# Software pipelining of the rope stage: each tile's squares, mean and power run one tile ahead of its rotation, on ACT, DVE and Pool

A Trainium2 kernel in raw Bass, reviewed for correctness before it was run.

## The reference

~~~python
import math
import jax, jax.numpy as jnp
from jax import lax
import numpy as np
D_MODEL = 1024
BATCH = 1
SEQ = 1024
DEPTH = 1
DEC_BATCH = 1
DEC_SEQ = 32
PAST_LEN = 512
CHUNK = 64
EPS = 1e-6
GLA_HEADS = 4
GLA_DK = D_MODEL // 8
GLA_DV = D_MODEL // 4
GLA_LOWRANK = 16
GLA_TAU = 16.0
GLA_BLOCK = 16
DIFF_HEADS = 8
DIFF_HD = D_MODEL // (2 * DIFF_HEADS)
DIFF_VD = 2 * DIFF_HD
ROPE_THETA = 10000.0
Q_BLOCK = 128
PEER_HEADS = 8
PEER_NKEYS = 128
PEER_NEXPERTS = PEER_NKEYS * PEER_NKEYS
PEER_DKEY = 256
PEER_TOPK = 16
PEER_BLOCK = 256
GLA_QK_W = GLA_HEADS * GLA_DK
GLA_V_W = GLA_HEADS * GLA_DV
DIFF_QK_W = DIFF_HEADS * 2 * DIFF_HD
DIFF_V_W = DIFF_HEADS * DIFF_VD
IN_SIZES = (GLA_QK_W, GLA_QK_W, GLA_V_W, GLA_V_W, GLA_LOWRANK, DIFF_QK_W, DIFF_QK_W, DIFF_V_W, 2 * D_MODEL)
IN_WIDTH = 2 * GLA_QK_W + 2 * GLA_V_W + GLA_LOWRANK + 2 * DIFF_QK_W + DIFF_V_W + 2 * D_MODEL
kernel_name = 'hybrid_gla_diffattn_peer_stream_step'
F32 = jnp.float32
def rmsnorm(x, gain):
    xf = x.astype(F32)
    y = xf * lax.rsqrt(jnp.mean(xf * xf, axis=-1, keepdims=True) + EPS)
    return (y * gain.astype(F32)).astype(x.dtype)
def modulate(x, gain, shift, scale):
    return rmsnorm(x, gain) * (1 + scale[:, None, :]) + shift[:, None, :]
def rope(x, pos):
    d = x.shape[-1]
    half = d // 2
    inv = ROPE_THETA ** (-jnp.arange(half, dtype=F32) / half)
    ang = pos.astype(F32)[:, None] * inv[None, :]
    ang = ang.reshape((1, ang.shape[0]) + (1,) * (x.ndim - 3) + (half,))
    cos, sin = jnp.cos(ang), jnp.sin(ang)
    xf = x.astype(F32)
    x1, x2 = xf[..., :half], xf[..., half:]
    return jnp.concatenate([x1 * cos - x2 * sin, x2 * cos + x1 * sin], axis=-1).astype(x.dtype)
def gla_recurrence(q, k, v, log_a, h0):
    B, L, H, _ = q.shape
    dv = v.shape[-1]
    n = L // GLA_BLOCK
    def blocks(t):
        return jnp.moveaxis(t.reshape(B, n, GLA_BLOCK, H, t.shape[-1]), 1, 0)
    causal = jnp.tril(jnp.ones((GLA_BLOCK, GLA_BLOCK), dtype=bool))
    def step(h, xs):
        qb, kb, vb, gb = xs
        b = jnp.cumsum(gb, axis=1)
        qe = qb * jnp.exp(b)
        ke = kb * jnp.exp(-b)
        a = jnp.where(causal, jnp.einsum('bthk,bshk->bhts', qe, ke), 0.0)
        o = jnp.einsum('bthk,bhkv->bthv', qe, h) + jnp.einsum('bhts,bshv->bthv', a, vb)
        b_last = b[:, -1]
        h = jnp.exp(b_last)[..., None] * h + jnp.einsum('bshk,bshv->bhkv', kb * jnp.exp(b_last[:, None] - b), vb)
        return h, o
    h, o = lax.scan(step, h0, (blocks(q), blocks(k), blocks(v), blocks(log_a)))
    o = jnp.moveaxis(o, 0, 1).reshape(B, L, H, dv)
    return o, h
def diff_attend(q1, q2, k1, k2, v, mask, lam):
    scale = DIFF_HD ** -0.5
    s1 = jnp.einsum('bqhd,bkhd->bhqk', q1, k1).astype(F32) * scale
    s2 = jnp.einsum('bqhd,bkhd->bhqk', q2, k2).astype(F32) * scale
    if mask is not None:
        s1 = jnp.where(mask, s1, -jnp.inf)
        s2 = jnp.where(mask, s2, -jnp.inf)
    p = jax.nn.softmax(s1, axis=-1) - lam * jax.nn.softmax(s2, axis=-1)
    return jnp.einsum('bhqk,bkhv->bqhv', p.astype(v.dtype), v)
def peer_ffn(x, w_pq, sub_keys1, sub_keys2, peer_u, peer_v):
    n = x.shape[0]
    pad = (-n) % PEER_BLOCK
    xb = jnp.pad(x, ((0, pad), (0, 0))).reshape(-1, PEER_BLOCK, D_MODEL)
    half = PEER_DKEY // 2
    def block(xt):
        q = (xt @ w_pq).reshape(PEER_BLOCK, PEER_HEADS, 2, half)
        s1 = jnp.einsum('thc,nc->thn', q[:, :, 0], sub_keys1)
        s2 = jnp.einsum('thc,nc->thn', q[:, :, 1], sub_keys2)
        v1, i1 = lax.top_k(s1, PEER_TOPK)
        v2, i2 = lax.top_k(s2, PEER_TOPK)
        cand = (v1[..., :, None] + v2[..., None, :]).reshape(PEER_BLOCK, PEER_HEADS, PEER_TOPK * PEER_TOPK)
        sc, ci = lax.top_k(cand, PEER_TOPK)
        e1 = jnp.take_along_axis(i1, ci // PEER_TOPK, axis=-1)
        e2 = jnp.take_along_axis(i2, ci % PEER_TOPK, axis=-1)
        idx = e1 * PEER_NKEYS + e2
        g = jax.nn.softmax(sc.astype(F32), axis=-1).astype(xt.dtype)
        act = jax.nn.gelu(jnp.einsum('td,thkd->thk', xt, peer_u[idx]), approximate=False)
        return jnp.einsum('thk,thkd->td', g * act, peer_v[idx])
    y = lax.map(block, xb)
    return y.reshape(-1, D_MODEL)[:n]
def trunk_layer(x, pos, c, past_k, past_v, gla_h0, lambda_init,
                norm1_gain, norm2_gain, w_mod, b_mod, w_in, w_alpha, b_alpha, gla_gain, w_gla_out,
                q_gain, k_gain, lam_q1, lam_k1, lam_q2, lam_k2, diff_gain, w_diff_out, w_out,
                w_pq, sub_keys1, sub_keys2, peer_u, peer_v):
    B, L, _ = x.shape
    mod = jax.nn.silu(c) @ w_mod + b_mod
    sh1, sc1, gt1, sh2, sc2, gt2 = jnp.split(mod, 6, axis=-1)
    h = modulate(x, norm1_gain, sh1, sc1)
    z = h @ w_in
    gq, gk, gv, gr, glr, dq, dk, dv, gates = jnp.split(z, np.cumsum(IN_SIZES)[:-1].tolist(), axis=-1)
    q = gq.reshape(B, L, GLA_HEADS, GLA_DK) * (GLA_DK ** -0.5)
    k = gk.reshape(B, L, GLA_HEADS, GLA_DK)
    v = gv.reshape(B, L, GLA_HEADS, GLA_DV)
    log_a = (jax.nn.log_sigmoid((glr @ w_alpha + b_alpha).astype(F32)) / GLA_TAU).reshape(B, L, GLA_HEADS, GLA_DK)
    pad = (-L) % GLA_BLOCK
    def prep(t):
        return jnp.pad(t.astype(F32), ((0, 0), (0, pad), (0, 0), (0, 0)))
    o_a, gla_state = gla_recurrence(prep(q), prep(k), prep(v), prep(log_a), gla_h0.astype(F32))
    o_a = o_a[:, :L].astype(x.dtype)
    o_a = rmsnorm(o_a, gla_gain) * jax.nn.silu(gr.reshape(B, L, GLA_HEADS, GLA_DV))
    y_a = o_a.reshape(B, L, GLA_V_W) @ w_gla_out
    qd = rope(rmsnorm(dq.reshape(B, L, DIFF_HEADS, 2, DIFF_HD), q_gain), pos)
    kd = rope(rmsnorm(dk.reshape(B, L, DIFF_HEADS, 2, DIFF_HD), k_gain), pos)
    k_rows = kd.reshape(B, L, DIFF_HEADS, 2 * DIFF_HD)
    v_rows = dv.reshape(B, L, DIFF_HEADS, DIFF_VD)
    lam = (jnp.exp(jnp.sum(lam_q1.astype(F32) * lam_k1.astype(F32)))
           - jnp.exp(jnp.sum(lam_q2.astype(F32) * lam_k2.astype(F32))) + lambda_init)
    q1, q2 = qd[..., 0, :], qd[..., 1, :]
    if past_k is None:
        k1, k2 = kd[..., 0, :], kd[..., 1, :]
        nq = L // Q_BLOCK
        def qblocks(t):
            return jnp.moveaxis(t.reshape((B, nq, Q_BLOCK) + t.shape[2:]), 1, 0)
        key_chunk = jnp.arange(L) // CHUNK
        def attend_block(args):
            q1b, q2b, qpos = args
            mask = (qpos[:, None] // CHUNK) >= key_chunk[None, :]
            return diff_attend(q1b, q2b, k1, k2, v_rows, mask, lam)
        o_b = lax.map(attend_block, (qblocks(q1), qblocks(q2), jnp.arange(L).reshape(nq, Q_BLOCK)))
        o_b = jnp.moveaxis(o_b, 0, 1).reshape(B, L, DIFF_HEADS, DIFF_VD)
    else:
        keys = jnp.concatenate([past_k.astype(k_rows.dtype), k_rows], axis=1)
        vals = jnp.concatenate([past_v.astype(v_rows.dtype), v_rows], axis=1)
        o_b = diff_attend(q1, q2, keys[..., :DIFF_HD], keys[..., DIFF_HD:], vals, None, lam)
    o_b = rmsnorm(o_b, diff_gain) * (1.0 - lambda_init)
    y_b = o_b.reshape(B, L, DIFF_V_W) @ w_diff_out
    g_a, g_b = jnp.split(gates, 2, axis=-1)
    mix = (jax.nn.sigmoid(g_a) * y_a + jax.nn.sigmoid(g_b) * y_b) @ w_out
    x = x + gt1[:, None, :] * mix
    h2 = modulate(x, norm2_gain, sh2, sc2)
    ff = peer_ffn(h2.reshape(B * L, D_MODEL), w_pq, sub_keys1, sub_keys2, peer_u, peer_v)
    x = x + gt2[:, None, :] * ff.reshape(B, L, D_MODEL)
    return x, k_rows, v_rows, gla_state.astype(x.dtype)
def setup_inputs(seed: int = 0) -> dict:
    key = jax.random.key(seed)
    ks = jax.random.split(key, 40)
    def nrm(k, shape, scale):
        return jax.random.normal(k, shape, F32) * scale
    def gain(k, shape):
        return 1.0 + 0.02 * jax.random.normal(k, shape, F32)
    D = D_MODEL
    return {
        'x_prompt': nrm(ks[0], (BATCH, SEQ, D), 1.0),
        'x_sample': nrm(ks[1], (DEC_BATCH, DEC_SEQ, D), 1.0),
        'c_prompt': nrm(ks[2], (BATCH, D), 1.0),
        'c_sample': nrm(ks[3], (DEC_BATCH, D), 1.0),
        'cache_k': nrm(ks[4], (DEPTH, DEC_BATCH, PAST_LEN, DIFF_HEADS, 2 * DIFF_HD), 1.0),
        'cache_v': nrm(ks[5], (DEPTH, DEC_BATCH, PAST_LEN, DIFF_HEADS, DIFF_VD), 1.0),
        'state_gla': nrm(ks[6], (DEPTH, DEC_BATCH, GLA_HEADS, GLA_DK, GLA_DV), GLA_DK ** -0.5),
        'norm1_gain': gain(ks[7], (DEPTH, D)),
        'norm2_gain': gain(ks[8], (DEPTH, D)),
        'w_mod': nrm(ks[9], (DEPTH, D, 6 * D), 0.5 * D ** -0.5),
        'b_mod': nrm(ks[10], (DEPTH, 6 * D), 0.01),
        'w_in': nrm(ks[11], (DEPTH, D, IN_WIDTH), D ** -0.5),
        'w_alpha': nrm(ks[12], (DEPTH, GLA_LOWRANK, GLA_QK_W), GLA_LOWRANK ** -0.5),
        'b_alpha': nrm(ks[13], (DEPTH, GLA_QK_W), 0.01),
        'gla_gain': gain(ks[14], (DEPTH, GLA_DV)),
        'w_gla_out': nrm(ks[15], (DEPTH, GLA_V_W, D), GLA_V_W ** -0.5),
        'q_gain': gain(ks[16], (DEPTH, 2, DIFF_HD)),
        'k_gain': gain(ks[17], (DEPTH, 2, DIFF_HD)),
        'lam_q1': nrm(ks[18], (DEPTH, DIFF_HD), 0.1),
        'lam_k1': nrm(ks[19], (DEPTH, DIFF_HD), 0.1),
        'lam_q2': nrm(ks[20], (DEPTH, DIFF_HD), 0.1),
        'lam_k2': nrm(ks[21], (DEPTH, DIFF_HD), 0.1),
        'diff_gain': gain(ks[22], (DEPTH, DIFF_VD)),
        'w_diff_out': nrm(ks[23], (DEPTH, DIFF_V_W, D), DIFF_V_W ** -0.5),
        'w_out': nrm(ks[24], (DEPTH, D, D), D ** -0.5),
        'w_pq': nrm(ks[25], (DEPTH, D, PEER_HEADS * PEER_DKEY), D ** -0.5),
        'sub_keys1': nrm(ks[26], (DEPTH, PEER_NKEYS, PEER_DKEY // 2), (PEER_DKEY // 2) ** -0.5),
        'sub_keys2': nrm(ks[27], (DEPTH, PEER_NKEYS, PEER_DKEY // 2), (PEER_DKEY // 2) ** -0.5),
        'peer_u': nrm(ks[28], (DEPTH, PEER_NEXPERTS, D), D ** -0.5),
        'peer_v': nrm(ks[29], (DEPTH, PEER_NEXPERTS, D), PEER_HEADS ** -0.5),
    }
def reference(x_prompt, x_sample, c_prompt, c_sample, cache_k, cache_v, state_gla,
              norm1_gain, norm2_gain, w_mod, b_mod, w_in, w_alpha, b_alpha, gla_gain, w_gla_out,
              q_gain, k_gain, lam_q1, lam_k1, lam_q2, lam_k2, diff_gain, w_diff_out, w_out,
              w_pq, sub_keys1, sub_keys2, peer_u, peer_v):
    pos_p = jnp.arange(x_prompt.shape[1])
    pos_s = cache_k.shape[2] + jnp.arange(x_sample.shape[1])
    h0_p = jnp.zeros((x_prompt.shape[0], GLA_HEADS, GLA_DK, GLA_DV), x_prompt.dtype)
    yp, ys = x_prompt, x_sample
    kp, vp, sp, ksm, vsm, ssm = [], [], [], [], [], []
    for l in range(DEPTH):
        lambda_init = 0.8 - 0.6 * math.exp(-0.3 * l)
        lw = (norm1_gain[l], norm2_gain[l], w_mod[l], b_mod[l], w_in[l], w_alpha[l], b_alpha[l],
              gla_gain[l], w_gla_out[l], q_gain[l], k_gain[l], lam_q1[l], lam_k1[l], lam_q2[l], lam_k2[l],
              diff_gain[l], w_diff_out[l], w_out[l], w_pq[l], sub_keys1[l], sub_keys2[l], peer_u[l], peer_v[l])
        yp, k_new, v_new, s_new = trunk_layer(yp, pos_p, c_prompt, None, None, h0_p, lambda_init, *lw)
        kp.append(k_new)
        vp.append(v_new)
        sp.append(s_new)
        ys, k_new, v_new, s_new = trunk_layer(ys, pos_s, c_sample, cache_k[l], cache_v[l], state_gla[l], lambda_init, *lw)
        ksm.append(k_new)
        vsm.append(v_new)
        ssm.append(s_new)
    return (yp, ys, jnp.stack(kp), jnp.stack(vp), jnp.stack(sp), jnp.stack(ksm), jnp.stack(vsm), jnp.stack(ssm))
_drawn_inputs = setup_inputs
def setup_inputs(seed=0):
    import zlib
    import numpy as np
    out = dict(_drawn_inputs(seed))
    spreads = {}
    factors = {'state_gla': 8.0,
     'norm2_gain': 6.621,
     'b_alpha': 8.0,
     'gla_gain': 8.0,
     'q_gain': 8.0,
     'k_gain': 2.888,
     'lam_q1': 3.174,
     'lam_q2': 8.0,
     'lam_k2': 6.517,
     'diff_gain': 8.0}
    for name, (base, spread) in spreads.items():
        noise = np.random.default_rng([zlib.crc32(name.encode()), seed]).standard_normal(out[name].shape)
        drawn = base * np.exp(spread * noise) if base else spread * noise
        out[name] = __import__('jax').numpy.asarray(drawn.astype(out[name].dtype))
    for name, factor in factors.items():
        out[name] = (out[name] * factor).astype(out[name].dtype)
    return out
~~~

## The kernel before

This version passed the check below.

Parts that the change does not touch are left out, as marked.

~~~python
import concourse.bass as bass
from concourse import mybir
from contextlib import ExitStack
F32 = mybir.dt.float32
U32 = mybir.dt.uint32
ACT = mybir.ActivationFunctionType
ALU = mybir.AluOpType
AX = mybir.AxisListType
D = 1024
P = 128
KC = D // P
SEQ, DEC = 1024, 32
PAST = 512
NT = SEQ // P
TILES = NT + 1
TOK = TILES * P
EPS = 1e-6
GH, GDK, GDV, GLR, GBLK = 4, 128, 256, 16, 16
GTAU = 16.0
DH, HD, VD = 8, 64, 128
LAM_INIT = 0.2
PH, NKEY, TOPK = 8, 128, 16
BANK = 512
GROUPS, GCOL = 3, TOK // 3
W_QK, W_GVR, W_GLR = 0, 2 * GH * GDK, 2 * GH * GDK + 2 * GH * GDV
W_D = W_GLR + GLR
W_GATE = W_D + 3 * D
SH1, SC1, GT1, SH2, SC2, GT2 = range(6)
ZV, ZR, ZQ, ZK, ZDV = range(5)
def hold(eng, passed, sem, value):
    if isinstance(value, int) and value <= 0:
        return
    eng.wait_ge(sem, value)
    eng.sem_inc(passed, 1)
def modulation(nc, sem, d):
    CH, RING = 6 * D // BANK, 3
    with ExitStack() as ctx:
        def sb(name, shape, dt=F32):
            return ctx.enter_context(nc.sbuf_tensor(name, shape, dt))
# ... lines 40 to 45 left out
        acc = ctx.enter_context(nc.psum_tensor("mod_acc", [2, 4, BANK], F32))
# ... lines 47 to 51 left out
        def _(sp):
            for s, c in enumerate((d["c_prompt"], d["c_sample"])):
                sp.dma_start(c_raw[:, s, :], c[0, :].rearrange("(p k) -> p k", k=KC)).then_inc(c_in, 16)
            sp.dma_start(bias[:], d["b_mod"].to_broadcast([2, 6 * D])).then_inc(small_in, 16)
            for n, g in enumerate(("norm1_gain", "norm2_gain")):
                sp.dma_start(gain[:, n, :], d[g].to_broadcast([2, D])).then_inc(small_in, 16)
            for c in range(CH):
                if c >= RING:
# ... lines 60 to 81 left out
        def _(dve):
            dve.wait_ge(small_in, 48)
            for c in range(CH):
                dve.wait_ge(chunk_done, c + 1)
                cols = slice(c * BANK, (c + 1) * BANK)
                nc.vector.tensor_tensor(rows[:, cols], acc[:, c % 4, :], bias[:, cols], ALU.add).then_inc(row_done, 1)
            dve.wait_ge(row_done, CH)
            for n, part in enumerate((SC1, SC2)):
                row = rows[:, part * D:(part + 1) * D]
                nc.vector.scalar_tensor_tensor(row, row, 1.0, gain[:, n, :], ALU.add, ALU.mult).then_inc(scaled, 1)
def norm_in(nc, sem, d, hT):
    with ExitStack() as ctx:
        def sb(name, shape, dt=F32):
            return ctx.enter_context(nc.sbuf_tensor(name, shape, dt))
# ... lines 96 to 101 left out
        tp = [ctx.enter_context(nc.psum_tensor(f"n1_tp{i}", [P, KC, P], F32)) for i in range(3)]
# ... lines 103 to 107 left out
        def _(sp):
            sp.dma_start(x[:, 0:NT, :], d["x_prompt"][0].rearrange("(t p) n -> p t n", p=P)).then_inc(x_in, 16)
            sp.wait_ge(pad_done, 1)
            sp.dma_start(x[0:DEC, NT, :], d["x_sample"][0]).then_inc(x_in, 16)
            sp.dma_start(ident[:], d["ident"]).then_inc(small_in, 16)
            for s in range(2):
# ... lines 114 to 116 left out
        def _(pool):
            nc.gpsimd.memset(x[:, NT, :], 0.0).then_inc(pad_done, 1)
            nc.gpsimd.memset(half[:], -0.5).then_inc(consts, 1)
            pool.wait_ge(consts, 1)
            pool.wait_ge(mean_ready, 1)
            nc.gpsimd.tensor_tensor(rstd[:], mse[:], half[:], ALU.pow).then_inc(rstd_ready, 1)
        @block.scalar
        def _(act):
            act.wait_ge(x_in, 32)
            for t in range(TILES):
                if t >= 2:
                    act.wait_ge(squared, t - 1)
                nc.scalar.activation(sq[:, t % 2, :], x[:, t, :], ACT.Square, scale=D ** -0.5,
                                     accum_out=ms[:, t:t + 1]).then_inc(squared, 1)
            with act.Fori(0, TILES // 3) as r:
                for u in range(3):
# ... lines 133 to 135 left out
        def _(dve):
            dve.wait_ge(squared, TILES)
            nc.vector.tensor_scalar(mse[:], ms[:], EPS, None, ALU.add).then_inc(mean_ready, 1)
            dve.wait_ge(rstd_ready, 1)
            dve.wait_ge(small_in, 48)
            def tile(t, u, s):
# ... lines 142 to 144 left out
                if t >= 3:
                    dve.wait_ge(turned, t - 2)
                nc.vector.tensor_tensor(h[u][:], xn[:, u, :], modb[:, s, 0, :], ALU.add).then_inc(h_ready, 1)
            for t in range(TILES):
                tile(t, t % 3, t // NT)
# ... lines 150 to 159 left out
def project(nc, sem, d, hT, qkT, laT):
    RING = 6
    U_T, U_L, U_A = 2 * GH * GROUPS, GROUPS, GH * GROUPS
    with ExitStack() as ctx:
        def sb(name, shape, dt=F32):
            return ctx.enter_context(nc.sbuf_tensor(name, shape, dt))
# ... lines 166 to 173 left out
        acc = [ctx.enter_context(nc.psum_tensor(f"pj_acc{i}", [P, BANK], F32)) for i in range(RING)]
# ... lines 175 to 182 left out
        UN = U0 + U_A
        PAIR = 2 * TILES
# ... lines 185 to 252 left out
        def _(act):
            act.sem_inc(freed, RING)
            act.sem_inc(staged, RING)
            def place(r, first, scale):
                for u in range(RING):
                    i, g = u // GROUPS, u % GROUPS
                    hold(act, passed, made, r * RING + (first * RING + u + 1))
                    dst = qkT[:, bass.ds(r * (2 * TOK) + (first * 2 + i) * TOK + g * GCOL, GCOL)]
                    nc.scalar.activation(dst, acc[u][:, 0:GCOL], ACT.Copy, scale=scale).then_inc(freed, 1)
            with act.Fori(0, GH // 2) as r:
                place(r, 0, GDK ** -0.5)
# ... lines 264 to 270 left out
            for u in range(U_A):
# ... lines 272 to 277 left out
                act.wait_ge(abs_done, u + 1)
                nc.scalar.activation(ex[:, b, :], ax[:, b, :], ACT.Exp, scale=-1.0).then_inc(exp_done, 1)
                act.wait_ge(exp_done, u + 1)
                nc.scalar.activation(lx[:, b, :], ex[:, b, :], ACT.Ln, bias=1.0).then_inc(ln_done, 1)
            def store(r, first, func):
                for u in range(PAIR):
                    hold(act, passed, made, r * PAIR + (UN + first * PAIR + u + 1))
# ... lines 285 to 291 left out
        def _(dve):
            dve.wait_ge(small_in, 48)
            for u in range(U_A):
                h, g, b = u // GROUPS, u % GROUPS, u % 2
                dve.wait_ge(ln_done, u + 1)
                nc.vector.tensor_scalar(mn[:, b, :], acc[(U0 + u) % RING][:, 0:GCOL], ba[:, h:h + 1], 0.0,
                                        ALU.add, ALU.min).then_inc(min_done, 1)
                dve.wait_ge(min_done, u + 1)
                nc.vector.tensor_tensor(mn[:, b, :], mn[:, b, :], lx[:, b, :], ALU.subtract).then_inc(sub_done, 1)
# ... lines 301 to 303 left out
def gla(nc, sem, d, hT, qkT, laT):
    UNITS, ROUND, STAGES = 6, 2 * TILES, 3
    NB = P // GBLK
    OFF = [GBLK * i * (i + 1) // 2 for i in range(NB + 1)]
    with ExitStack() as ctx:
        def sb(name, shape, dt=F32):
            return ctx.enter_context(nc.sbuf_tensor(name, shape, dt))
        def ps(name, shape):
            return ctx.enter_context(nc.psum_tensor(name, shape, F32))
# ... lines 313 to 346 left out
        def at(r, u, each, c):
            return r * (3 * each) + (u * each + c)
        def over_tiles(eng, tile):
            for u in range(3):
                tile(0, u, P)
# ... lines 352 to 360 left out
        def _(sp):
            sp.dma_start(ident[:], d["ident"]).then_inc(small_in, 16)
            sp.dma_start(causal[:], d["causal"]).then_inc(small_in, 16)
            sp.dma_start(gain[:], d["gla_gain"].to_broadcast([P, GDV])).then_inc(small_in, 16)
            sp.dma_start(state[1][:], d["state_gla"][0, 0].rearrange("h k v -> k h v")).then_inc(small_in, 16)
            def load(r, u):
# ... lines 367 to 394 left out
        def _(pool):
            for t in (cum, k_blk, state[0]):
                nc.gpsimd.memset(t[:], 0.0).then_inc(consts, 1)
            nc.gpsimd.memset(ones[:], 1.0).then_inc(consts, 1)
            nc.gpsimd.memset(half[:], -0.5).then_inc(consts, 1)
            def weights(r, c):
                cols = d["w_in"][0, :, bass.ds(r * (2 * BANK) + (W_D + c * BANK), BANK)]
# ... lines 402 to 405 left out
            def tile(r, u, n):
                hold(pool, passed, mean_ready, at(r, u, 1, 1))
                nc.gpsimd.tensor_tensor(rstd[0:n, :], mse[0:n, :], half[0:n, :], ALU.pow).then_inc(rstd_ready, 1)
                if u > 0 and not (isinstance(r, int) and r == 2):
                    hold(pool, passed, unit_made, r * ROUND + u * TILES)
# ... lines 411 to 413 left out
        def _(act):
# ... lines 415 to 421 left out
            def tile(r, u, n):
# ... lines 423 to 438 left out
                for h in range(GH):
                    nc.scalar.activation(sq[0:n, h, :], p_o[0:n, h, :], ACT.Square, scale=GDV ** -0.5,
                                         accum_out=ms[0:n, h:h + 1]).then_inc(squared, 1)
                evacuate(r, u, 4, UNITS)
                hold(act, passed, turned, at(r, u, 1, 1))
# ... lines 444 to 446 left out
        def _(dve):
# ... lines 448 to 450 left out
            def tile(r, u, n):
                nb = n // GBLK
                s = state[0 if n == P else 1]
                for h in range(GH):
                    nc.vector.tensor_tensor_scan(cum[:, h, 1:n + 1], ones[:, 0:n], laT[:, h, bass.ds(r * (3 * P) + u * P, n)],
                                                 0.0, ALU.mult, ALU.add).then_inc(scanned, 1)
                hold(dve, passed, scanned, at(r, u, GH, GH))
                for h in range(GH):
# ... lines 459 to 477 left out
                for h in range(GH):
                    nc.vector.scalar_tensor_tensor(s[:, h, :], s[:, h, :], e_cum[:, h, n - 1:n], p_kv[:, h, :],
                                                   ALU.mult, ALU.add).then_inc(state_ready, 1)
                hold(dve, passed, squared, at(r, u, GH, GH))
                nc.vector.tensor_scalar(mse[0:n, :], ms[0:n, :], EPS, None, ALU.add).then_inc(mean_ready, 1)
                hold(dve, passed, rstd_ready, at(r, u, 1, 1))
                for h in range(GH):
                    o = nc.vector.scalar_tensor_tensor(on[0:n, h * GDV:(h + 1) * GDV], p_o[0:n, h, :], rstd[0:n, h:h + 1],
                                                       gain[0:n, :], ALU.mult, ALU.mult)
                o.then_inc(normed, 1)
                hold(dve, passed, normed, at(r, u, 1, 1))
                nc.vector.tensor_tensor(on[0:n, :], on[0:n, :], gate[u][0:n, :], ALU.mult).then_inc(gated, 1)
# ... lines 490 to 518 left out
                    nc.tensor.matmul(p_o[0:n, h, :], attn[0:n, h, 0:n], v[u][0:n, h * GDV:(h + 1) * GDV], start=True, stop=False)
                    nc.tensor.matmul(p_o[0:n, h, :], q_cum[:, h, 0:n], s[:, h, :], start=False, stop=True).then_inc(out_made, 1)
                for h in range(GH):
                    hold(pe, passed, placed_k, at(r, u, GH, h + 1))
                    nc.tensor.matmul(p_kv[:, h, :], k_tok[0:n, h, :], v[u][0:n, h * GDV:(h + 1) * GDV],
                                     start=True, stop=True).then_inc(kv_made, 1)
                project(r, u, 4, UNITS)
                hold(pe, passed, gated, at(r, u, 1, 1))
                for k in range(KC):
                    tr = nc.tensor.transpose(p_t[:, k, 0:n], on[0:n, k * P:(k + 1) * P], ident[0:n, 0:n])
                tr.then_inc(turned, 1)
            over_tiles(pe, tile)
def rope(nc, sem, d):
    N = 2 * DH
    H = HD // 2
    with ExitStack() as ctx:
        def sb(name, shape, dt=F32):
            return ctx.enter_context(nc.sbuf_tensor(name, shape, dt))
        ident = sb("rp_ident", [P, P])
        gains = sb("rp_gains", [P, 2, 2 * HD])
        cs, sn = sb("rp_cos", [P, TILES, H]), sb("rp_sin", [P, TILES, H])
        x = [sb(f"rp_x{i}", [P, 2, D]) for i in range(2)]
        cache = [sb(f"rp_cache{i}", [P, D]) for i in range(2)]
        sq = sb("rp_sq", [P, 2, D])
        ms, mse, rstd, half = (sb("rp_" + n, [P, 2 * N]) for n in ("ms", "mse", "rstd", "half"))
        own, other = sb("rp_own", [P, 2, 2 * HD]), sb("rp_other", [P, 2, 2 * HD])
        xn, xa, xb = (sb("rp_" + n, [P, 2, D]) for n in ("xn", "xa", "xb"))
        y = sb("rp_y", [P, 2, D])
        tT = [sb(f"rp_tT{i}", [P, DH, P]) for i in range(2)]
        p_t = [ctx.enter_context(nc.psum_tensor(f"rp_p_t{i}", [P, DH, P], F32)) for i in range(2)]
        names = "small_in consts squared summed mean rstd normed tabled own other rotated turned placed passed"
        (small_in, consts, squared, summed, mean_ready, rstd_ready, normed, tabled, own_done, other_done, rotated,
         turned, placed, passed) = (sem("rp_" + n) for n in names.split())
        krow_out = sem("rp_krow_out", True)
        x_in = [sem(f"rp_x_in{i}") for i in range(2)]
        c_in = [sem(f"rp_c_in{i}") for i in range(2)]
        t_out = [sem(f"rp_t_out{i}") for i in range(2)]
        v_out = sem("rp_v_out")
        block = ctx.enter_context(nc.Block())
        def at(r, u, each, c):
            return r * (2 * each) + (u * each + c)
        def over_tiles(eng, tile):
            for u in range(2):
                tile(0, u, P)
            with eng.Fori(1, NT // 2) as r:
                for u in range(2):
                    tile(r, u, P)
            tile(NT // 2, 0, DEC)
        @block.sync
        def _(sp):
            sp.dma_start(ident[:], d["ident"]).then_inc(small_in, 16)
            for a, g in enumerate(("q_gain", "k_gain")):
                sp.dma_start(gains[:, a, :], d[g].rearrange("o a c -> o (a c)").to_broadcast([P, 2 * HD])).then_inc(small_in, 16)
            sp.dma_start(cs[:], d["rope_cos"].rearrange("(t p) c -> p t c", p=P)).then_inc(small_in, 16)
            sp.dma_start(sn[:], d["rope_sin"].rearrange("(t p) c -> p t c", p=P)).then_inc(small_in, 16)
            def load(r, u, n):
                hold(sp, passed, normed, at(r, u, 1, 1))
                rows = d["z"][bass.ds(r * (2 * P) + u * P, P), ZQ * D:(ZK + 1) * D]
                sp.dma_start(x[u][:], rows.rearrange("p (a n) -> p a n", a=2)).then_inc(x_in[u], 16)
            over_tiles(sp, load)
            z_v = d["z"][:, ZDV * D:(ZDV + 1) * D]
            sp.dma_start(d["v_prompt"][0, 0].rearrange("t h v -> t (h v)"), z_v[0:SEQ, :]).then_inc(v_out, 16)
            sp.dma_start(d["v_sample"][0, 0].rearrange("t h v -> t (h v)"), z_v[SEQ:SEQ + DEC, :]).then_inc(v_out, 16)
            for c in range(PAST // P):
                if c >= 2:
                    sp.wait_ge(turned, 2 + 2 * TILES + c - 1)
                sp.dma_start(cache[c % 2][:], d["cache_k"][0, 0, c * P:(c + 1) * P].rearrange("t h v -> t (h v)")).then_inc(c_in[c % 2], 16)
            sp.wait_ge(v_out, 32)
        @block.gpsimd
        def _(pool):
            nc.gpsimd.memset(half[:], -0.5).then_inc(consts, 1)
            pool.wait_ge(consts, 1)
            def tile(r, u, n):
                hold(pool, passed, mean_ready, at(r, u, 1, 1))
                nc.gpsimd.tensor_tensor(rstd[:], mse[:], half[:], ALU.pow).then_inc(rstd_ready, 1)
                hold(pool, passed, rotated, at(r, u, 1, 1))
                dst = (d["k_prompt"][0, 0, bass.ds(r * (2 * P) + u * P, P)] if n == P else d["k_sample"][0, 0])
                nc.gpsimd.dma_start(dst.rearrange("t h c -> t (h c)"), y[0:n, 1, :]).then_inc(krow_out, 16)
            over_tiles(pool, tile)
            pool.wait_ge(krow_out, 16 * TILES)
        @block.scalar
        def _(act):
            def place(r, u, j, cols, name):
                hold(act, passed, turned, at(r, u, 2, j + 3))
                hold(act, passed, t_out[j], at(r, u, 16, 0))
                nc.scalar.activation(tT[j][:], p_t[j][:], ACT.Copy).then_inc(placed, 1)
                hold(act, passed, placed, at(r, u, 2, j + 3))
                act.dma_start(d[name][:, :, cols].rearrange("h p t -> p h t"), tT[j][:]).then_inc(t_out[j], 16)
            def tile(r, u, n):
                hold(act, passed, x_in[u], r * 16 + 16)
                hold(act, passed, summed, at(r, u, 1, 1))
                nc.scalar.activation(sq[:], x[u][:], ACT.Square, scale=HD ** -0.5).then_inc(squared, 1)
                cols = bass.ds(r * (2 * P) + u * P, P)
                for j, name in enumerate(("qT", "kT")):
                    place(r, u, j, cols, name)
            over_tiles(act, tile)
            for c in range(PAST // P):
                j = c % 2
                n = 2 + 2 * TILES + c
                act.wait_ge(turned, n + 1)
                act.wait_ge(t_out[j], 16 * (TILES + c // 2))
                nc.scalar.activation(tT[j][:], p_t[j][:], ACT.Copy).then_inc(placed, 1)
                act.wait_ge(placed, n + 1)
                act.dma_start(d["kT"][:, :, TOK + c * P:TOK + (c + 1) * P].rearrange("h p t -> p h t"), tT[j][:]).then_inc(t_out[j], 16)
            for j in range(2):
                act.wait_ge(t_out[j], 16 * (TILES + PAST // P // 2))
        @block.vector
        def _(dve):
            dve.wait_ge(small_in, 80)
            dve.sem_inc(normed, 2)
            dve.sem_inc(summed, 1)
            def halves(ap):
                return ap.rearrange("p (m e c) -> p m e c", m=2, e=2)
            def tile(r, u, n):
                t = r * 2 + u
                c, s = cs[:, bass.ds(t, 1), :], sn[:, bass.ds(t, 1), :]
                c = cs[:].rearrange("p t c -> p (t c)")[:, bass.ds(r * (2 * H) + u * H, H)]
                s = sn[:].rearrange("p t c -> p (t c)")[:, bass.ds(r * (2 * H) + u * H, H)]
                c4 = c.unsqueeze(1).to_broadcast([P, 4, H])
                s2 = s.unsqueeze(1).to_broadcast([P, 2, H])
                hold(dve, passed, other_done, at(r, u, 1, 1))
                for a in range(2):
                    scale = (HD ** -0.5, 1.0)[a]
                    g = gains[:, a, :]
                    nc.vector.scalar_tensor_tensor(own[:, a, :].rearrange("p (m c) -> p m c", m=4),
                                                   g.rearrange("p (m c) -> p m c", m=4), scale, c4, ALU.mult, ALU.mult)
                    gh, oh = halves(g), halves(other[:, a, :])
                    nc.vector.scalar_tensor_tensor(oh[:, :, 0, :], gh[:, :, 1, :], -scale, s2, ALU.mult, ALU.mult)
                    w = nc.vector.scalar_tensor_tensor(oh[:, :, 1, :], gh[:, :, 0, :], scale, s2, ALU.mult, ALU.mult)
                w.then_inc(tabled, 1)
                hold(dve, passed, squared, at(r, u, 1, 1))
                nc.vector.tensor_reduce(ms[:], sq[:].rearrange("p a (g c) -> p (a g) c", c=HD), AX.X, ALU.add).then_inc(summed, 1)
                hold(dve, passed, summed, at(r, u, 1, 2))
                nc.vector.tensor_scalar(mse[:], ms[:], EPS, None, ALU.add).then_inc(mean_ready, 1)
                hold(dve, passed, rstd_ready, at(r, u, 1, 1))
                nc.vector.tensor_tensor(xn[:].rearrange("p a (g c) -> p (a g) c", c=HD), x[u][:].rearrange("p a (g c) -> p (a g) c", c=HD),
                                        rstd[:].unsqueeze(2).to_broadcast([P, 2 * N, HD]), ALU.mult).then_inc(normed, 1)
                hold(dve, passed, normed, at(r, u, 1, 3))
                for a in range(2):
                    o = own[:, a, :].unsqueeze(1).to_broadcast([P, DH, 2 * HD])
                    nc.vector.tensor_tensor(xa[:, a, :].rearrange("p (h c) -> p h c", h=DH), xn[:, a, :].rearrange("p (h c) -> p h c", h=DH), o, ALU.mult)
                    for e in range(2):
                        for m in range(2):
                            def part(ap, e):
                                return ap.rearrange("p (h m e c) -> p h m e c", h=DH, m=2, e=2)[:, :, m, e, :]
                            f = other[:, a, :].rearrange("p (m e c) -> p m e c", m=2, e=2)[:, m, e, :].unsqueeze(1).to_broadcast([P, DH, H])
                            b = nc.vector.tensor_tensor(part(xb[:, a, :], e), part(xn[:, a, :], 1 - e), f, ALU.mult)
                b.then_inc(other_done, 1)
                hold(dve, passed, other_done, at(r, u, 1, 2))
                hold(dve, passed, turned, at(r, u, 2, 2))
                hold(dve, passed, krow_out, at(r, u, 16, 0))
                nc.vector.tensor_tensor(y[:], xa[:], xb[:], ALU.add).then_inc(rotated, 1)
            dve.sem_inc(other_done, 1)
            dve.sem_inc(turned, 2)
            dve.sem_inc(placed, 2)
            over_tiles(dve, tile)
        @block.tensor
        def _(pe):
            pe.wait_ge(small_in, 80)
            def tile(r, u, n):
                hold(pe, passed, rotated, at(r, u, 1, 1))
                for j in range(2):
                    hold(pe, passed, placed, at(r, u, 2, j + 1))
                    for h in range(DH):
                        tr = nc.tensor.transpose(p_t[j][:, h, :], y[:, j, h * P:(h + 1) * P], ident[:])
                    tr.then_inc(turned, 1)
            over_tiles(pe, tile)
            for c in range(PAST // P):
                j = c % 2
                pe.wait_ge(c_in[j], 16 * (c // 2 + 1))
                pe.wait_ge(placed, 2 * TILES + c + 1)
                for h in range(DH):
                    tr = nc.tensor.transpose(p_t[j][:, h, :], cache[j][:, h * P:(h + 1) * P], ident[:])
                tr.then_inc(turned, 1)
def attend(nc, sem, d, obT, oaT):
    KEYS = TOK + PAST
    HALF = P // 2
    UNITS = []
    for i in range(NT):
        tiles = [(j * P, j, P) for j in range(i + 1)]
# ... lines 699 to 702 left out
    NU = len(UNITS)
    GRP = [(i, g) for i, (_, _, tiles, _) in enumerate(UNITS) for g in range(0, len(tiles), 4)]
    NG = len(GRP)
    assert NG % 2 == 0
    with ExitStack() as ctx:
        def sb(name, shape, dt=F32):
            return ctx.enter_context(nc.sbuf_tensor(name, shape, dt))
        def ps(name, shape):
            return ctx.enter_context(nc.psum_tensor(name, shape, F32))
# ... lines 712 to 741 left out
        def _(sp):
            sp.dma_start(ident[:], d["ident"]).then_inc(small_in, 16)
            for n, name in enumerate(("lam_q1", "lam_k1", "lam_q2", "lam_k2")):
                sp.dma_start(lamv[:, n, :], d[name].to_broadcast([P, HD])).then_inc(small_in, 16)
            sp.dma_start(gain[:], d["diff_gain"].to_broadcast([P, VD])).then_inc(small_in, 16)
            sp.dma_start(oaT[:], d["oaT"].rearrange("k p t -> p k t")).then_inc(oa_in, 16)
            with sp.Fori(0, DH // 2) as r:
# ... lines 749 to 758 left out
        def _(pool):
            nc.gpsimd.memset(half[:], -0.5).then_inc(consts, 1)
            for u in range(2):
                nc.gpsimd.memset(out[u][:, NT, :], 0.0).then_inc(consts, 1)
            pool.wait_ge(consts, 3)
            with pool.Fori(0, DH // 2) as r:
                for u in range(2):
                    hold(pool, passed, mean_ready, at(r, u, 1, 1))
                    nc.gpsimd.tensor_tensor(rstd[:], mse[:], half[:], ALU.pow).then_inc(rstd_ready, 1)
        @block.tensor
        def _(pe):
# ... lines 770 to 813 left out
        def _(act):
# ... lines 815 to 837 left out
            with act.Fori(0, DH // 2) as r:
                for u in range(2):
# ... lines 840 to 844 left out
                    hold(act, passed, out_read, at(r, u, NU, 2 + NU))
                    nc.scalar.activation(sq[:], out[u][:], ACT.Square, scale=VD ** -0.5).then_inc(squared, 1)
                    hold(act, passed, head_turned, at(r, u, 1, 1))
                    nc.scalar.activation(obT[:, bass.ds(r * (2 * TOK) + u * TOK, SEQ)], p_s[0][:], ACT.Copy)
# ... lines 849 to 851 left out
        def _(dve):
# ... lines 853 to 857 left out
            dve.wait_ge(lam_a, 1)
            nc.vector.tensor_reduce(lams[:], lamp[:], AX.X, ALU.add).then_inc(lam_a, 1)
            nc.vector.tensor_scalar(gain[:], gain[:], 1.0 - LAM_INIT, None, ALU.mult).then_inc(lam_a, 1)
            dve.wait_ge(lam_b, 1)
            nc.vector.tensor_tensor(nlam[:], lame[:, 1:2], lame[:, 0:1], ALU.subtract).then_inc(lam_c, 1)
            dve.wait_ge(lam_c, 1)
            nc.vector.tensor_scalar(nlam[:], nlam[:], -LAM_INIT, None, ALU.add).then_inc(lam_c, 1)
            dve.wait_ge(lam_c, 2)
            dve.wait_ge(consts, 3)
# ... lines 867 to 878 left out
            def combine(r, u, i):
# ... lines 880 to 887 left out
                nc.vector.scalar_tensor_tensor(mix[0:n, 0:nk], prob[1][0:n, 0:nk], ratio[0:n, b:b + 1], prob[0][0:n, 0:nk],
                                               ALU.mult, ALU.add).then_inc(mixed, 1)
            def read_out(r, u, i):
                n, b = UNITS[i][1], (u * NU + i) % 2
                G = max(G for G, (a, _) in enumerate(GRP) if a == i)
# ... lines 893 to 895 left out
            with dve.Fori(0, DH // 2) as r:
                for u in range(2):
# ... lines 898 to 903 left out
                    hold(dve, passed, squared, at(r, u, 1, 1))
                    nc.vector.tensor_reduce(ms[:], sq[:], AX.X, ALU.add).then_inc(summed, 1)
                    hold(dve, passed, summed, at(r, u, 1, 1))
                    nc.vector.tensor_scalar(mse[:], ms[:], EPS, None, ALU.add).then_inc(mean_ready, 1)
                    hold(dve, passed, rstd_ready, at(r, u, 1, 1))
                    nc.vector.tensor_tensor(sq[:], out[u][:], rstd[:].unsqueeze(2).to_broadcast([P, TILES, VD]),
                                            ALU.mult).then_inc(normed, 1)
                    hold(dve, passed, normed, at(r, u, 1, 1))
                    nc.vector.tensor_tensor(sq[:], sq[:], gain[:].unsqueeze(1).to_broadcast([P, TILES, VD]),
                                            ALU.mult).then_inc(gained, 1)
def merge(nc, sem, d, hT, oaT, obT):
    UNIT = 2 * GROUPS
    with ExitStack() as ctx:
        def sb(name, shape, dt=F32):
            return ctx.enter_context(nc.sbuf_tensor(name, shape, dt))
# ... lines 919 to 922 left out
        p = [[ctx.enter_context(nc.psum_tensor(f"mg_p{b}_{n}", [P, BANK], F32)) for n in range(4)] for b in range(2)]
# ... lines 924 to 963 left out
        def _(dve):
            dve.sem_inc(multiplied, 2)
            dve.sem_inc(summed, UNIT + 1 - GROUPS)
            def unit(r, u):
# ... lines 968 to 976 left out
                nc.vector.tensor_tensor(m[i][:, g * GCOL:(g + 1) * GCOL], prod[b][:, 0, :], prod[b][:, 1, :],
                                        ALU.add).then_inc(summed, 1)
            for u in range(UNIT):
                unit(0, u)
# ... lines 981 to 991 left out
def mix_out(nc, sem, d, h2T):
    with ExitStack() as ctx:
        def sb(name, shape, dt=F32):
            return ctx.enter_context(nc.sbuf_tensor(name, shape, dt))
# ... lines 996 to 1003 left out
        p_m = [ctx.enter_context(nc.psum_tensor(f"mo_pm{b}", [P, D], F32)) for b in range(2)]
        p_t = ctx.enter_context(nc.psum_tensor("mo_pt", [P, KC, P], F32))
# ... lines 1006 to 1011 left out
        def at(r, u, each, c):
            return r * (2 * each) + (u * each + c)
        def over_tiles(eng, tile):
            for u in range(2):
                tile(0, u, 0)
# ... lines 1017 to 1023 left out
        def _(sp):
# ... lines 1025 to 1029 left out
            def tile(r, u, s):
                hold(sp, passed, added, at(r, u, 1, -1))
                sp.dma_start(mt[u][:], d["mT"][:, :, cols(r, u)].rearrange("k p t -> p k t")).then_inc(t_in[u], 16)
                if s:
                    sp.wait_ge(consts, 3)
                    sp.dma_start(x[u][0:DEC, :], d["x_sample"][0]).then_inc(t_in[u], 16)
                else:
                    sp.dma_start(x[u][:], d["x_prompt"][0, cols(r, u)]).then_inc(t_in[u], 16)
            over_tiles(sp, tile)
        @block.gpsimd
        def _(pool):
            nc.gpsimd.memset(half[:], -0.5).then_inc(consts, 1)
            pool.wait_ge(consts, 1)
            def tile(r, u, s):
                hold(pool, passed, mean_ready, at(r, u, 1, 1))
                nc.gpsimd.tensor_tensor(rstd[:], mse[:], half[:], ALU.pow).then_inc(rstd_ready, 1)
                hold(pool, passed, shifted, at(r, u, 1, 1))
                nc.gpsimd.dma_start(d["x1"][cols(r, u), :], x1[u][:]).then_inc(x1_out[u], 16)
# ... lines 1048 to 1058 left out
        def _(pe):
            pe.wait_ge(small_in, 64)
            def tile(r, u, s):
# ... lines 1062 to 1067 left out
                mm.then_inc(made, 1)
            def turn(r, u, s):
                hold(pe, passed, shifted, at(r, u, 1, 1))
                hold(pe, passed, placed, at(r, u, 1, 0))
# ... lines 1072 to 1086 left out
        def _(act):
            def tile(r, u, s):
                hold(act, passed, added, at(r, u, 1, 1))
                nc.scalar.activation(sq[:], x1[u][:], ACT.Square, scale=D ** -0.5, accum_out=ms[:]).then_inc(squared, 1)
                hold(act, passed, turned, at(r, u, 1, 1))
                nc.scalar.activation(h2T[:, :, cols(r, u)], p_t[:], ACT.Copy).then_inc(placed, 1)
            over_tiles(act, tile)
        @block.vector
        def _(dve):
            dve.wait_ge(small_in, 64)
            def tile(r, u, s):
# ... lines 1098 to 1101 left out
                hold(dve, passed, x1_out[u], r * 32)
                nc.vector.tensor_tensor(x1[u][:], xm[:], x[u][:], ALU.add).then_inc(added, 1)
                hold(dve, passed, squared, at(r, u, 1, 1))
                nc.vector.tensor_scalar(mse[:], ms[:], EPS, None, ALU.add).then_inc(mean_ready, 1)
                hold(dve, passed, rstd_ready, at(r, u, 1, 1))
                nc.vector.scalar_tensor_tensor(xs[:], x1[u][:], rstd[:], rows[:, s, 2, :], ALU.mult, ALU.mult).then_inc(normed, 1)
                hold(dve, passed, normed, at(r, u, 1, 1))
                hold(dve, passed, turned, at(r, u, 1, -1))
                nc.vector.tensor_tensor(h2[u][:], xs[:], rows[:, s, 1, :], ALU.add).then_inc(shifted, 1)
            over_tiles(dve, tile)
def keys(nc, sem, d, h2T):
    UNIT = 2 * GROUPS
    with ExitStack() as ctx:
        def sb(name, shape, dt=F32):
            return ctx.enter_context(nc.sbuf_tensor(name, shape, dt))
# ... lines 1117 to 1121 left out
        p_q = [ctx.enter_context(nc.psum_tensor(f"ky_pq{g}", [P, BANK], F32)) for g in range(GROUPS)]
        p_s = [ctx.enter_context(nc.psum_tensor(f"ky_ps{g}", [P, GROUPS, NKEY], F32)) for g in range(TILES // 3)]
# ... lines 1124 to 1194 left out
def retrieve(nc, sem, d):
    SLOTS = PH * TOPK
    W, RING = 8, 16
    ROUNDS = SLOTS // RING
    FAR = -3.0e38
    SHARE = (1, 5, 9, 13)
    SEGMENTS = [(0, 2, True), (2, 3, False), (5, 3, True)]
    ON_DVE = sum(n * len(SHARE) for _, n, shared in SEGMENTS if shared)
    ON_PE = SLOTS - ON_DVE
    with ExitStack() as ctx:
        def sb(name, shape, dt=F32):
            return ctx.enter_context(nc.sbuf_tensor(name, shape, dt))
# ... lines 1207 to 1230 left out
        ffn = ctx.enter_context(nc.psum_tensor("rt_ffn", [P, D], F32))
# ... lines 1232 to 1239 left out
        def at(r, u, each, c):
            return r * (2 * each) + (u * each + c)
        def over_tiles(eng, tile):
            with eng.Fori(0, NT // 2) as r:
                for u in range(2):
# ... lines 1245 to 1355 left out
        def _(dve):
# ... lines 1357 to 1363 left out
            STEPS = 18
# ... lines 1365 to 1471 left out
SCRATCH = {"mod": (2, 6 * D), "z": (TOK, 5 * D), "qT": (DH, P, TOK), "kT": (DH, P, TOK + PAST), "oaT": (KC, P, TOK), "mT": (KC, P, TOK), "x1": (TOK, D), "h2": (TOK, D),
           "scores": (TOK, 2 * PH, NKEY)}
def trunk(nc, d):
    for name, shape in SCRATCH.items():
        if name not in d:
            d[name] = nc.dram_tensor("scratch_" + name, shape, F32, kind="Internal").ap()
    def stage(build, *args):
        with ExitStack() as ctx:
            used = []
            def sem(name, software_dma=False):
                if software_dma:
                    return nc.alloc_semaphore(name)
                used.append(ctx.enter_context(nc.semaphore(name)))
# ... lines 1485 to 1492 left out
    with ExitStack() as outer:
        hT = outer.enter_context(nc.sbuf_tensor("hT", [P, KC, TOK], F32))
        stage(norm_in, hT)
        with ExitStack() as inner:
            qkT = inner.enter_context(nc.sbuf_tensor("qkT", [P, 2 * GH * TOK], F32))
            laT = inner.enter_context(nc.sbuf_tensor("laT", [P, GH, TOK], F32))
# ... lines 1499 to 1501 left out
        oaT = outer.enter_context(nc.sbuf_tensor("oaT", [P, KC, TOK], F32))
        obT = outer.enter_context(nc.sbuf_tensor("obT", [P, DH * TOK], F32))
        stage(attend, obT, oaT)
        stage(merge, hT, oaT, obT)
    with ExitStack() as outer:
        h2T = outer.enter_context(nc.sbuf_tensor("h2T", [P, KC, TOK], F32))
# ... lines 1508 to 1522 left out
_OUTS = [("y_prompt", (1, SEQ, D)), ("y_sample", (1, DEC, D)),
         ("k_prompt", (1, 1, SEQ, DH, 2 * HD)), ("v_prompt", (1, 1, SEQ, DH, VD)), ("gla_prompt", (1, 1, GH, GDK, GDV)),
         ("k_sample", (1, 1, DEC, DH, 2 * HD)), ("v_sample", (1, 1, DEC, DH, VD)), ("gla_sample", (1, 1, GH, GDK, GDV))]
def kernel(**inputs):
# ... lines 1527 to 1530 left out
    for name, a in _inputs(inputs).items():
        arrays["in_" + name] = a
        d[name] = nc.dram_tensor("in_" + name, a.shape, mybir.dt.from_np(a.dtype), kind="ExternalInput").ap()
    for name, shape in _OUTS:
        d[name] = nc.dram_tensor("out_" + name, shape, F32, kind="ExternalOutput").ap()
# ... lines 1536 to 1539 left out
~~~

## The change

The rope stage normalises and rotates the q and k rows of nine tiles, and each tile used to wait through the whole ACT square, DVE mean, Pool power chain before it could be rotated. The change splits each engine's work into a front half (square, mean or power) and a back half (place, rotate or store). A helper `ahead` issues the front of tile t+1 before the back of tile t, so the statistics chain overlaps the rotation. `rstd` becomes a pair of buffers chosen by tile parity, and `mse` gets a wait on `rstd_ready` before it is rewritten.

~~~diff
--- before.py
+++ after.py
@@ -539,9 +539,10 @@
         cs, sn = sb("rp_cos", [P, TILES, H]), sb("rp_sin", [P, TILES, H])
         x = [sb(f"rp_x{i}", [P, 2, D]) for i in range(2)]
         cache = [sb(f"rp_cache{i}", [P, D]) for i in range(2)]
         sq = sb("rp_sq", [P, 2, D])
-        ms, mse, rstd, half = (sb("rp_" + n, [P, 2 * N]) for n in ("ms", "mse", "rstd", "half"))
+        ms, mse, half = (sb("rp_" + n, [P, 2 * N]) for n in ("ms", "mse", "half"))
+        rstd = [sb(f"rp_rstd{u}", [P, 2 * N]) for u in range(2)]
         own, other = sb("rp_own", [P, 2, 2 * HD]), sb("rp_other", [P, 2, 2 * HD])
         xn, xa, xb = (sb("rp_" + n, [P, 2, D]) for n in ("xn", "xa", "xb"))
         y = sb("rp_y", [P, 2, D])
         tT = [sb(f"rp_tT{i}", [P, DH, P]) for i in range(2)]
@@ -563,8 +564,19 @@
             with eng.Fori(1, NT // 2) as r:
                 for u in range(2):
                     tile(r, u, P)
             tile(NT // 2, 0, DEC)
+        def ahead(eng, front, back):
+            def turn(r, u):
+                front(r, u + 1)
+                back(r, u, P)
+            front(0, 0)
+            turn(0, 0)
+            turn(0, 1)
+            with eng.Fori(1, NT // 2) as r:
+                turn(r, 0)
+                turn(r, 1)
+            back(NT // 2, 0, DEC)
         @block.sync
         def _(sp):
             sp.dma_start(ident[:], d["ident"]).then_inc(small_in, 16)
             for a, g in enumerate(("q_gain", "k_gain")):
@@ -587,15 +599,16 @@
         @block.gpsimd
         def _(pool):
             nc.gpsimd.memset(half[:], -0.5).then_inc(consts, 1)
             pool.wait_ge(consts, 1)
-            def tile(r, u, n):
+            def power(r, u):
                 hold(pool, passed, mean_ready, at(r, u, 1, 1))
-                nc.gpsimd.tensor_tensor(rstd[:], mse[:], half[:], ALU.pow).then_inc(rstd_ready, 1)
+                nc.gpsimd.tensor_tensor(rstd[u % 2][:], mse[:], half[:], ALU.pow).then_inc(rstd_ready, 1)
+            def store(r, u, n):
                 hold(pool, passed, rotated, at(r, u, 1, 1))
                 dst = (d["k_prompt"][0, 0, bass.ds(r * (2 * P) + u * P, P)] if n == P else d["k_sample"][0, 0])
                 nc.gpsimd.dma_start(dst.rearrange("t h c -> t (h c)"), y[0:n, 1, :]).then_inc(krow_out, 16)
-            over_tiles(pool, tile)
+            ahead(pool, power, store)
             pool.wait_ge(krow_out, 16 * TILES)
         @block.scalar
         def _(act):
             def place(r, u, j, cols, name):
@@ -603,16 +616,17 @@
                 hold(act, passed, t_out[j], at(r, u, 16, 0))
                 nc.scalar.activation(tT[j][:], p_t[j][:], ACT.Copy).then_inc(placed, 1)
                 hold(act, passed, placed, at(r, u, 2, j + 3))
                 act.dma_start(d[name][:, :, cols].rearrange("h p t -> p h t"), tT[j][:]).then_inc(t_out[j], 16)
+            def square(r, u):
+                hold(act, passed, x_in[u % 2], r * 16 + 16 * (1 + u // 2))
+                hold(act, passed, summed, at(r, u, 1, 1))
+                nc.scalar.activation(sq[:], x[u % 2][:], ACT.Square, scale=HD ** -0.5).then_inc(squared, 1)
             def tile(r, u, n):
-                hold(act, passed, x_in[u], r * 16 + 16)
-                hold(act, passed, summed, at(r, u, 1, 1))
-                nc.scalar.activation(sq[:], x[u][:], ACT.Square, scale=HD ** -0.5).then_inc(squared, 1)
                 cols = bass.ds(r * (2 * P) + u * P, P)
                 for j, name in enumerate(("qT", "kT")):
                     place(r, u, j, cols, name)
-            over_tiles(act, tile)
+            ahead(act, square, tile)
             for c in range(PAST // P):
                 j = c % 2
                 n = 2 + 2 * TILES + c
                 act.wait_ge(turned, n + 1)
@@ -628,11 +642,15 @@
             dve.sem_inc(normed, 2)
             dve.sem_inc(summed, 1)
             def halves(ap):
                 return ap.rearrange("p (m e c) -> p m e c", m=2, e=2)
+            def mean(r, u):
+                hold(dve, passed, squared, at(r, u, 1, 1))
+                nc.vector.tensor_reduce(ms[:], sq[:].rearrange("p a (g c) -> p (a g) c", c=HD), AX.X, ALU.add).then_inc(summed, 1)
+                hold(dve, passed, summed, at(r, u, 1, 2))
+                hold(dve, passed, rstd_ready, at(r, u, 1, 0))
+                nc.vector.tensor_scalar(mse[:], ms[:], EPS, None, ALU.add).then_inc(mean_ready, 1)
             def tile(r, u, n):
-                t = r * 2 + u
-                c, s = cs[:, bass.ds(t, 1), :], sn[:, bass.ds(t, 1), :]
                 c = cs[:].rearrange("p t c -> p (t c)")[:, bass.ds(r * (2 * H) + u * H, H)]
                 s = sn[:].rearrange("p t c -> p (t c)")[:, bass.ds(r * (2 * H) + u * H, H)]
                 c4 = c.unsqueeze(1).to_broadcast([P, 4, H])
                 s2 = s.unsqueeze(1).to_broadcast([P, 2, H])
@@ -645,15 +663,11 @@
                     gh, oh = halves(g), halves(other[:, a, :])
                     nc.vector.scalar_tensor_tensor(oh[:, :, 0, :], gh[:, :, 1, :], -scale, s2, ALU.mult, ALU.mult)
                     w = nc.vector.scalar_tensor_tensor(oh[:, :, 1, :], gh[:, :, 0, :], scale, s2, ALU.mult, ALU.mult)
                 w.then_inc(tabled, 1)
-                hold(dve, passed, squared, at(r, u, 1, 1))
-                nc.vector.tensor_reduce(ms[:], sq[:].rearrange("p a (g c) -> p (a g) c", c=HD), AX.X, ALU.add).then_inc(summed, 1)
-                hold(dve, passed, summed, at(r, u, 1, 2))
-                nc.vector.tensor_scalar(mse[:], ms[:], EPS, None, ALU.add).then_inc(mean_ready, 1)
                 hold(dve, passed, rstd_ready, at(r, u, 1, 1))
                 nc.vector.tensor_tensor(xn[:].rearrange("p a (g c) -> p (a g) c", c=HD), x[u][:].rearrange("p a (g c) -> p (a g) c", c=HD),
-                                        rstd[:].unsqueeze(2).to_broadcast([P, 2 * N, HD]), ALU.mult).then_inc(normed, 1)
+                                        rstd[u][:].unsqueeze(2).to_broadcast([P, 2 * N, HD]), ALU.mult).then_inc(normed, 1)
                 hold(dve, passed, normed, at(r, u, 1, 3))
                 for a in range(2):
                     o = own[:, a, :].unsqueeze(1).to_broadcast([P, DH, 2 * HD])
                     nc.vector.tensor_tensor(xa[:, a, :].rearrange("p (h c) -> p h c", h=DH), xn[:, a, :].rearrange("p (h c) -> p h c", h=DH), o, ALU.mult)
@@ -670,9 +684,9 @@
                 nc.vector.tensor_tensor(y[:], xa[:], xb[:], ALU.add).then_inc(rotated, 1)
             dve.sem_inc(other_done, 1)
             dve.sem_inc(turned, 2)
             dve.sem_inc(placed, 2)
-            over_tiles(dve, tile)
+            ahead(dve, mean, tile)
         @block.tensor
         def _(pe):
             pe.wait_ge(small_in, 80)
             def tile(r, u, n):
~~~

## The check

The check is the build for the chip, then a run in the instruction-level simulator with its race detector on. The run must end, and the outputs must be finite and agree with the reference within bounds. The ways it can end:

A. it passes
B. a data race: two accesses to the same memory (SBUF, PSUM or DRAM) that nothing orders, a PSUM bank conflict among them
C. a semaphore race: a wait that different increments can meet, or an increment or clear that is not ordered with a wait and can change what the wait sees
D. deadlock or hang: instructions wait on each other for ever, whether the build finds the cycle, the simulator stops, or the run times out
E. NaN or inf turns up in an output or on the way
F. wrong values: finite, but they differ from the reference by more than the check allows
G. a read of memory that was never written or still holds another tile's data, or an access out of bounds
H. the build refuses the kernel: no space, an operand or instruction that the hardware rules do not allow, or a check of the builder such as low-precision accumulation
I. the chip stops the program with an error

## The review, before the run

Write t = 2r+u, so that `at(r, u, each, c)` is t·each+c. `ahead` issues front 0, front 1, back 0, front 2, back 1, and so on. The loop over r = 1..3 covers fronts 3..8 and backs 2..7, and `back(NT // 2, 0, DEC)` is back 8. That is nine of each. The call with u = 2 is valid in `at`.

**Checked and found safe**
- `x_in`: `r * 16 + 16 * (1 + u // 2)` gives 16 for t=0, 32 for t=2 and 16r+32 for t=2r+2. `x[u % 2]` matches. Load t waits `normed` ≥ t+1, which is xn(t-2) done, so one DMA is in flight per semaphore.
- `sq`: square(t) waits `summed` ≥ t+1. With the initial 1, this means reduce(t-1) is done.
- `mse`: ts(t), the `tensor_scalar` of mean(t), waits `rstd_ready` ≥ t, so Pool has finished reading the previous value. The value 0 at t=0 is skipped.
- `rstd[u % 2]`: power(t+2) waits `mean_ready` ≥ t+3. That increment comes from mean(t+2), which follows back(t), where xn(t) was waited for through `normed`.
- `y`: the add still waits `turned` ≥ 2t+2 and `krow_out` ≥ 16t. Pool issues store(t-1) after power(t) and before power(t+1).
- `xa`, `xb`, `own`, `other`: the `normed` and `other_done` waits still cover the previous tile.
- Deadlock: mean(t+1) needs square(t+1). That needs load(t+1), hence xn(t-1), and ACT's tile(t-1), hence the add of back(t-1). Both precede mean(t+1) on DVE. back(t) needs power(t) and store(t-1), and neither depends on back(t). There is no cycle.
- Numerics, shapes and space: the operations are unchanged, the added buffer is 128 bytes per partition, and the removed `c, s` lines were dead.

**The doubtful place: `ms`**
`ms` is still one buffer, and only DVE touches it. Before the change, each tile waited `rstd_ready` after reading `ms`. Pool could raise that only after `mean_ready`, so ts(t) was finished before reduce(t+1).

In steady state the new order is still covered. ts(t+1) precedes xn(t) in DVE order, and back(t) waits for xn(t) through `hold(dve, passed, normed, at(r, u, 1, 3))` before reduce(t+2).

The prologue has no back between its first two means. DVE runs reduce(0), ts(0), reduce(1), ts(1). Between ts(0), which reads `ms`, and reduce(1), which writes it, the only wait is `squared` ≥ 2. That comes from square(1), which waited `summed` ≥ 2, which is reduce(0). Nothing in this chain includes ts(0). The wait that would include it, `hold(dve, passed, rstd_ready, at(r, u, 1, 0))` with value 1, comes after reduce(1).

So one write after read on a single engine has only queue order behind it. In practice ts(0) handles 32 elements per partition while square(1) handles 2048, so values should not change.

The question is whether the detector accepts queue order. The Trainium skill, "VectorE: DVE Perf Modes", says the drain between Vector instructions is not a data-visibility fence, though its measurement concerns reads after writes. The kernel treats same-engine hazards strictly. `norm_in` waits on ACT's own `squared` before rewriting a discarded `sq` slot, and rope holds `other_done` before rewriting `own` and `other`. No bare same-engine overwrite is visible in the version that passed. This points to a detector that wants a semaphore.

The least trusted place is `mean` in the prologue, where `tensor_reduce(ms[:], ...)` of tile 1 follows the `tensor_scalar` of tile 0. Moving the `rstd_ready` hold above the reduce, or using two `ms` buffers, would close it.

A 0.39, B 0.53, C 0.02, D 0.02, E 0.005, F 0.015, G 0.005, H 0.01, I 0.005

Forecast: B

## The result

The version failed with a data race.

~~~text
RaceCondition: Single-core race (core 0)
WRITE(rp_ms) without proper synchronization with prior op READ(rp_ms) which is DVE instruction #641, but this WRITE is only synchronized with DVE instructions through #640.
Prior Instruction I-5230 : DVE TensorScalarPtr out=[dt.float32@rp_mse_set:[[32, 128], [1, 32]]] in=[dt.float32@rp_ms_set:[[32, 128], [1, 32]], 0.000001] op0=AluOpType.add reverse0=False op1=AluOpType.bypass reverse1=False apply_transpose=False is_tensor_scalar_addr=False is_scalar_tensor_tensor=False is_tensor_tensor_scan=False negate_second_output=False  update:S[rp_mean]++1
Current Instruction I-5233 : DVE TensorReduce out=[dt.float32@rp_ms_set:[[32, 128], [1, 32]]] in=[dt.float32@rp_sq_set:[[2048, 128], [64, 32], [1, 64]]] op=AluOpType.add axis=AxisListType.X  update:S[rp_summed]++1
~~~

## The repair

A later version passed the same check. Against the failing version:

~~~diff
--- before.py
+++ after.py
@@ -638,22 +638,22 @@
                 act.wait_ge(t_out[j], 16 * (TILES + PAST // P // 2))
         @block.vector
         def _(dve):
             dve.wait_ge(small_in, 80)
             dve.sem_inc(normed, 2)
             dve.sem_inc(summed, 1)
             def halves(ap):
                 return ap.rearrange("p (m e c) -> p m e c", m=2, e=2)
             def mean(r, u):
+                hold(dve, passed, rstd_ready, at(r, u, 1, 0))
                 hold(dve, passed, squared, at(r, u, 1, 1))
                 nc.vector.tensor_reduce(ms[:], sq[:].rearrange("p a (g c) -> p (a g) c", c=HD), AX.X, ALU.add).then_inc(summed, 1)
                 hold(dve, passed, summed, at(r, u, 1, 2))
-                hold(dve, passed, rstd_ready, at(r, u, 1, 0))
                 nc.vector.tensor_scalar(mse[:], ms[:], EPS, None, ALU.add).then_inc(mean_ready, 1)
             def tile(r, u, n):
                 c = cs[:].rearrange("p t c -> p (t c)")[:, bass.ds(r * (2 * H) + u * H, H)]
                 s = sn[:].rearrange("p t c -> p (t c)")[:, bass.ds(r * (2 * H) + u * H, H)]
                 c4 = c.unsqueeze(1).to_broadcast([P, 4, H])
                 s2 = s.unsqueeze(1).to_broadcast([P, 2, H])
                 hold(dve, passed, other_done, at(r, u, 1, 1))
                 for a in range(2):
                     scale = (HD ** -0.5, 1.0)[a]
~~~

## Which parts matter

Each of these was run through the same check:

- only the part of the repair at lines 647 to 647 (from `hold(dve, passed, squared, at(r, u, 1, 1))`) of the failing version: passed the check
- only the part of the repair at lines 650 to 650 (from `hold(dve, passed, rstd_ready, at(r, u, 1, 0))`) of the failing version: failed with a data race, as before

## Why

**The fault.** `ms` is a single buffer that only DVE touches. In `mean`, the `tensor_reduce(ms[:], ...)` writes it and the `tensor_scalar(mse[:], ms[:], ...)` reads it. `ahead` starts with `front(0, 0)`, and the following `turn(0, 0)` begins with `front(0, 1)`. DVE therefore runs two means with no back half between them. This is the only such place. Every later front follows a back.

With t = 2r+u, the first two means give DVE this sequence. Values that come to zero emit nothing.

1. It waits `squared` ≥ 1, and reduce of tile 0 writes `ms`, which brings `summed` to 2.
2. It waits `summed` ≥ 2. The `rstd_ready` hold has value 0 and is skipped.
3. The `tensor_scalar` of tile 0 reads `ms` and raises `mean_ready`.
4. It waits `squared` ≥ 2, and reduce of tile 1 writes `ms`.
5. Only after that comes `hold(dve, passed, rstd_ready, at(r, u, 1, 0))`, with value 1.

The wait in step 4 is met by the square of tile 1. That square waited `summed` ≥ 2, which the reduce of tile 0 provides. Nothing in the chain includes the completion of step 3.

The message says the same. The prior READ is a `TensorScalarPtr` from `rp_ms` into `rp_mse` (#641). The current WRITE is a `TensorReduce` into `rp_ms`, synchronised only through #640. The instruction names I-5230 and I-5233 leave two between them. That matches one `hold`, a wait and an increment of `passed`, and not a whole back half. Which instruction #640 is, the message does not say; it lies before the reader.

In the old order each tile waited `rstd_ready` after its `tensor_scalar`, before the next reduce. In the new steady state, back(t) comes between mean(t+1) and mean(t+2). It waits for its own `xn` write through `normed`, and that write follows the `tensor_scalar` of tile t+1 on DVE. Only the prologue lost its cover.

**The repair.** It puts the `rstd_ready` hold before the reduce. For tile 1 the value is 1. Pool raises that only after `mean_ready` ≥ 1, which the `tensor_scalar` of tile 0 raises on completion. The later write of `ms` is thus ordered after the earlier read. This is a real ordering through Pool, so it is a cure.

The runs of parts agree. Adding the hold at line 647, with the old one left in place, passed. Removing the hold at line 650 alone failed as before. The removal is tidying: once the wait stands above the reduce, it also covers the overwrite of `mse`, and a second wait for the same value adds nothing.

The repair leaves the two `rstd` buffers, the `x_in` counts and the order in `ahead` as they were, and the repaired version passed. The buffers and the counts have no part in the fault; the order in `ahead` exposed it, but did not itself have to change.

**Not settled.** Two `ms` buffers should also remove this overwrite, but that was not run. No chip run or timing is shown, so neither the gain from the pipelining nor the cost of the earlier wait is known.

## On a chip

Harm on a chip looks unlikely, but no chip run is shown. By the code, reduce of tile 1 must wait for a ScalarE square of 2048 elements per partition, while the unordered reader handles 32 on the same in-order queue. The Trainium skill's page "VectorE: DVE Perf Modes" warns that the drain between Vector operations is not a visibility fence, but its measurements are of a read after a write, so they do not settle this overwrite after a read.

## The review in hindsight

The review was right in both letter and place. The deciding step was to look at the prologue apart from the steady state: "The prologue has no back between its first two means." It then followed `squared` ≥ 2 back to the reduce of tile 0 and found that "Nothing in this chain includes ts(0)." The tool's message confirms exactly that pair of instructions.

It also named the repair in advance: "Moving the `rstd_ready` hold above the reduce". The runs of parts show that adding this wait is what matters.

The remaining doubt was whether the detector accepts queue order on one engine, and this kept 0.39 on a pass. The review leaned on the code's own habit, the `squared` wait in `norm_in` and the `other_done` hold in rope. That was sound evidence, and the result bears it out.

The claims it marked safe were not contradicted, since the repaired version passed with those lines unchanged, except that the `rstd_ready` hold for `mse` now stands earlier. One sentence was a little wide: "No bare same-engine overwrite is visible" passes over the accumulating TensorE matmuls into `p_o` in `gla`, which write one region with no wait between them.

## What to carry to other kernels

When a stage is split so that one half runs a tile ahead, trace the prologue separately: two front halves run back to back there without the waits that the back half supplies. For every buffer that stays single, find the wait or explicit drain that includes the completion of its last reader, even when reader and next writer are on the same engine. Here the detector did not count queue order on DVE as synchronisation. A wait that exists but stands after the write does not protect that write; its position matters.
